# Reordering of the normalisation pipeline across engines, with first weight splits and first products moved ahead of the last normalisation chunk

A Trainium2 kernel in raw Bass, reviewed for correctness before it was run.

## The reference

~~~python
import jax, jax.numpy as jnp
from jax import lax
import numpy as np
D_MODEL = 1024
BATCH = 1
SEQ = 1024
DEPTH = 2
GRID_W = 64
CTX_LEN = 256
Q_BLOCK = 128
ROPE_THETA = 10000.0
EPS = 1e-6
GQA_HEADS = 16
GQA_KV_HEADS = 4
GQA_HEAD_DIM = D_MODEL // GQA_HEADS
GQA_GROUP = GQA_HEADS // GQA_KV_HEADS
MLA_HEADS = 16
MLA_NOPE_DIM = 64
MLA_ROPE_DIM = 32
MLA_V_DIM = 64
MLA_Q_RANK = 384
MLA_KV_RANK = 256
MLA_QK_DIM = MLA_NOPE_DIM + MLA_ROPE_DIM
D_FF = -(-8 * D_MODEL // (3 * 256)) * 256
N_MIXERS = 2
N_A = (DEPTH + 1) // 2
N_B = DEPTH // 2
kernel_name = "hybrid_gqa_mla_prefix_dit"
def rmsnorm(x, g):
    x32 = x.astype(jnp.float32)
    y = x32 * lax.rsqrt(jnp.mean(x32 * x32, axis=-1, keepdims=True) + EPS)
    return (y * g.astype(jnp.float32)).astype(x.dtype)
def modulate(h, shift, scale):
    return h * (1 + scale) + shift
def axial_rope(rows, rot_dim):
    n = rot_dim // 4
    inv = ROPE_THETA ** (-jnp.arange(n, dtype=jnp.float32) / n)
    row = jnp.repeat(jnp.arange(rows, dtype=jnp.float32), GRID_W)
    col = jnp.tile(jnp.arange(GRID_W, dtype=jnp.float32), rows)
    ang = jnp.concatenate([row[:, None] * inv, col[:, None] * inv], axis=-1)
    return jnp.cos(ang), jnp.sin(ang)
def apply_rope(x, cos, sin):
    half = x.shape[-1] // 2
    x32 = x.astype(jnp.float32)
    x1, x2 = x32[..., :half], x32[..., half:]
    c = cos[None, :, None, :]
    s = sin[None, :, None, :]
    return jnp.concatenate([x1 * c - x2 * s, x2 * c + x1 * s], axis=-1).astype(x.dtype)
def attend_blocks(q, k, v, scale):
    B, S, Hkv, G, dq = q.shape
    nb = S // Q_BLOCK
    qb = q.reshape(B, nb, Q_BLOCK, Hkv, G, dq).transpose(1, 0, 2, 3, 4, 5)
    def one(qblk):
        s = jnp.einsum('bqhgd,bthd->bhgqt', qblk, k).astype(jnp.float32) * scale
        p = jax.nn.softmax(s, axis=-1).astype(v.dtype)
        return jnp.einsum('bhgqt,bthd->bqhgd', p, v)
    out = lax.map(one, qb)
    dv = v.shape[-1]
    return out.transpose(1, 0, 2, 3, 4, 5).reshape(B, S, Hkv * G * dv)
def gqa_mixer(h, hc, cos, sin, w_qkv, q_norm, k_norm, w_o, with_ctx_out):
    def project(t):
        B, T, _ = t.shape
        qkv = t @ w_qkv
        q = qkv[..., :GQA_HEADS * GQA_HEAD_DIM].reshape(B, T, GQA_HEADS, GQA_HEAD_DIM)
        k = qkv[..., GQA_HEADS * GQA_HEAD_DIM:(GQA_HEADS + GQA_KV_HEADS) * GQA_HEAD_DIM].reshape(B, T, GQA_KV_HEADS, GQA_HEAD_DIM)
        v = qkv[..., (GQA_HEADS + GQA_KV_HEADS) * GQA_HEAD_DIM:].reshape(B, T, GQA_KV_HEADS, GQA_HEAD_DIM)
        return rmsnorm(q, q_norm), rmsnorm(k, k_norm), v
    B, S, _ = h.shape
    q, k, v = project(h)
    qc, kc, vc = project(hc)
    q = apply_rope(q, cos, sin)
    k = apply_rope(k, cos, sin)
    scale = GQA_HEAD_DIM ** -0.5
    k_all = jnp.concatenate([kc, k], axis=1)
    v_all = jnp.concatenate([vc, v], axis=1)
    y = attend_blocks(q.reshape(B, S, GQA_KV_HEADS, GQA_GROUP, GQA_HEAD_DIM), k_all, v_all, scale) @ w_o
    yc = None
    if with_ctx_out:
        Bc, Tc = hc.shape[0], hc.shape[1]
        yc = attend_blocks(qc.reshape(Bc, Tc, GQA_KV_HEADS, GQA_GROUP, GQA_HEAD_DIM), kc, vc, scale) @ w_o
    return y, yc
def mla_mixer(h, hc, cos, sin, w_in, q_a_norm, q_b, kv_a_norm, kv_b, w_o, with_ctx_out):
    def project(t):
        B, T, _ = t.shape
        a = t @ w_in
        q_a = a[..., :MLA_Q_RANK]
        kv_a = a[..., MLA_Q_RANK:MLA_Q_RANK + MLA_KV_RANK]
        k_rope = a[..., MLA_Q_RANK + MLA_KV_RANK:][:, :, None, :]
        q = (rmsnorm(q_a, q_a_norm) @ q_b).reshape(B, T, MLA_HEADS, MLA_QK_DIM)
        kv = (rmsnorm(kv_a, kv_a_norm) @ kv_b).reshape(B, T, MLA_HEADS, MLA_NOPE_DIM + MLA_V_DIM)
        return q[..., :MLA_NOPE_DIM], q[..., MLA_NOPE_DIM:], kv[..., :MLA_NOPE_DIM], k_rope, kv[..., MLA_NOPE_DIM:]
    def assemble(q_nope, q_rope, k_nope, k_rope):
        q = jnp.concatenate([q_nope, q_rope], axis=-1)
        k = jnp.concatenate([k_nope, jnp.broadcast_to(k_rope, k_nope.shape[:3] + (MLA_ROPE_DIM,))], axis=-1)
        return q, k
    B, S, _ = h.shape
    q_nope, q_rope, k_nope, k_rope, v = project(h)
    q_rope = apply_rope(q_rope, cos, sin)
    k_rope = apply_rope(k_rope, cos, sin)
    q, k = assemble(q_nope, q_rope, k_nope, k_rope)
    qc_nope, qc_rope, kc_nope, kc_rope, vc = project(hc)
    qc, kc = assemble(qc_nope, qc_rope, kc_nope, kc_rope)
    scale = MLA_QK_DIM ** -0.5
    k_all = jnp.concatenate([kc, k], axis=1)
    v_all = jnp.concatenate([vc, v], axis=1)
    y = attend_blocks(q[:, :, :, None, :], k_all, v_all, scale) @ w_o
    yc = None
    if with_ctx_out:
        yc = attend_blocks(qc[:, :, :, None, :], kc, vc, scale) @ w_o
    return y, yc
def swiglu(h, w_gate_up, w_down):
    gu = h @ w_gate_up
    return (jax.nn.silu(gu[..., :D_FF]) * gu[..., D_FF:]) @ w_down
def setup_inputs(seed: int = 0) -> dict:
    key = jax.random.key(seed)
    ks = jax.random.split(key, 24)
    def nrm(k, shape, scale):
        return jax.random.normal(k, shape, jnp.float32) * scale
    D = D_MODEL
    return {
        "x": nrm(ks[0], (BATCH, SEQ, D), 1.0),
        "c": nrm(ks[1], (BATCH, D), 1.0),
        "ctx": nrm(ks[2], (BATCH, CTX_LEN, D), 1.0),
        "c_ctx": nrm(ks[3], (D,), 1.0),
        "norm1": 1.0 + nrm(ks[4], (DEPTH, D), 0.02),
        "norm2": 1.0 + nrm(ks[5], (DEPTH, D), 0.02),
        "w_mod": nrm(ks[6], (DEPTH, D, 6 * D), 0.5 * D ** -0.5),
        "b_mod": nrm(ks[7], (DEPTH, 6 * D), 0.02),
        "w_gate_up": nrm(ks[8], (DEPTH, D, 2 * D_FF), D ** -0.5),
        "w_down": nrm(ks[9], (DEPTH, D_FF, D), D_FF ** -0.5),
        "gqa_w_qkv": nrm(ks[10], (N_A, D, (GQA_HEADS + 2 * GQA_KV_HEADS) * GQA_HEAD_DIM), D ** -0.5),
        "gqa_q_norm": 1.0 + nrm(ks[11], (N_A, GQA_HEAD_DIM), 0.02),
        "gqa_k_norm": 1.0 + nrm(ks[12], (N_A, GQA_HEAD_DIM), 0.02),
        "gqa_w_o": nrm(ks[13], (N_A, GQA_HEADS * GQA_HEAD_DIM, D), (GQA_HEADS * GQA_HEAD_DIM) ** -0.5),
        "mla_w_in": nrm(ks[14], (N_B, D, MLA_Q_RANK + MLA_KV_RANK + MLA_ROPE_DIM), D ** -0.5),
        "mla_q_a_norm": 1.0 + nrm(ks[15], (N_B, MLA_Q_RANK), 0.02),
        "mla_q_b": nrm(ks[16], (N_B, MLA_Q_RANK, MLA_HEADS * MLA_QK_DIM), MLA_Q_RANK ** -0.5),
        "mla_kv_a_norm": 1.0 + nrm(ks[17], (N_B, MLA_KV_RANK), 0.02),
        "mla_kv_b": nrm(ks[18], (N_B, MLA_KV_RANK, MLA_HEADS * (MLA_NOPE_DIM + MLA_V_DIM)), MLA_KV_RANK ** -0.5),
        "mla_w_o": nrm(ks[19], (N_B, MLA_HEADS * MLA_V_DIM, D), (MLA_HEADS * MLA_V_DIM) ** -0.5),
        "final_norm": 1.0 + nrm(ks[20], (D,), 0.02),
    }
def reference(x, c, ctx, c_ctx, norm1, norm2, w_mod, b_mod, w_gate_up, w_down,
              gqa_w_qkv, gqa_q_norm, gqa_k_norm, gqa_w_o,
              mla_w_in, mla_q_a_norm, mla_q_b, mla_kv_a_norm, mla_kv_b, mla_w_o,
              final_norm):
    S = x.shape[1]
    rows = S // GRID_W
    cos_a, sin_a = axial_rope(rows, GQA_HEAD_DIM)
    cos_b, sin_b = axial_rope(rows, MLA_ROPE_DIM)
    sc = jax.nn.silu(c)
    scc = jax.nn.silu(c_ctx)
    xc = ctx
    for i in range(DEPTH):
        last = i == DEPTH - 1
        mod = sc @ w_mod[i] + b_mod[i]
        modc = scc @ w_mod[i] + b_mod[i]
        sh1, s1, g1, sh2, s2, g2 = [m[:, None, :] for m in jnp.split(mod, 6, axis=-1)]
        sh1c, s1c, g1c, sh2c, s2c, g2c = jnp.split(modc, 6, axis=-1)
        h = modulate(rmsnorm(x, norm1[i]), sh1, s1)
        hc = modulate(rmsnorm(xc, norm1[i]), sh1c, s1c)
        j = i // N_MIXERS
        if i % N_MIXERS == 0:
            y, yc = gqa_mixer(h, hc, cos_a, sin_a, gqa_w_qkv[j], gqa_q_norm[j], gqa_k_norm[j], gqa_w_o[j],
                              not last)
        else:
            y, yc = mla_mixer(h, hc, cos_b, sin_b, mla_w_in[j], mla_q_a_norm[j], mla_q_b[j],
                              mla_kv_a_norm[j], mla_kv_b[j], mla_w_o[j], not last)
        x = x + g1 * y
        x = x + g2 * swiglu(modulate(rmsnorm(x, norm2[i]), sh2, s2), w_gate_up[i], w_down[i])
        if not last:
            xc = xc + g1c * yc
            xc = xc + g2c * swiglu(modulate(rmsnorm(xc, norm2[i]), sh2c, s2c), w_gate_up[i], w_down[i])
    return rmsnorm(x, final_norm)
_drawn_inputs = setup_inputs
def setup_inputs(seed=0):
    import zlib
    import numpy as np
    out = dict(_drawn_inputs(seed))
    spreads = {}
    factors = {'ctx': 5.906,
     'norm1': 8.0,
     'norm2': 6.318,
     'gqa_q_norm': 8.0,
     'gqa_k_norm': 8.0,
     'mla_q_a_norm': 8.0,
     'mla_kv_a_norm': 8.0,
     'final_norm': 2.963}
    for name, (base, spread) in spreads.items():
        noise = np.random.default_rng([zlib.crc32(name.encode()), seed]).standard_normal(out[name].shape)
        drawn = base * np.exp(spread * noise) if base else spread * noise
        out[name] = __import__('jax').numpy.asarray(drawn.astype(out[name].dtype))
    for name, factor in factors.items():
        out[name] = (out[name] * factor).astype(out[name].dtype)
    return out
~~~

## The kernel before

This version passed the check below.

Parts that the change does not touch are left out, as marked.

~~~python
from contextlib import ExitStack
import concourse.bass as bass
import numpy as np
from concourse import mybir
F32 = mybir.dt.float32
F32R = mybir.dt.float32r
ALU = mybir.AluOpType
ACT = mybir.ActivationFunctionType
AX_X = mybir.AxisListType.X
P = 128
D = 1024
KD = D // P
CTX = 256
SEQ = 1024
TOK = CTX + SEQ
NKT = TOK // P
DFF = 2816
NFF = DFF // P
HEADS = 16
GQA_HD = 64
GQA_KV = 4
NOPE = 64
ROPE = 32
QK_MLA = NOPE + ROPE
V_DIM = 64
Q_RANK = 384
KV_RANK = 256
W_IN_TILES = 6
GRID_W = 64
EPS = 1e-6
BANK = 512
MOD_COLS = 6 * KD
LAT_CHUNKS = ((256, 512), (768, 512))
ALL_CHUNKS = (LAT_CHUNKS[0], (0, 256), LAT_CHUNKS[1])
def stream_of(chunk):
    return 0 if chunk[0] >= CTX else 1
def semaphores(nc, ctx, tag):
    taken = []
    def sem(name):
        taken.append(nc.alloc_semaphore(tag + name))
# ... lines 41 to 46 left out
def modulation(nc, g, layer):
# ... lines 48 to 50 left out
    with ExitStack() as ctx:
        tag = f"mod{layer}_"
        sb = lambda n, s, d=F32: ctx.enter_context(nc.sbuf_tensor(tag + n, s, d))
        ps = lambda n, s, d=F32: ctx.enter_context(nc.psum_tensor(tag + n, s, d))
# ... lines 55 to 150 left out
class Norm:
    def __init__(self, nc, g, ctx, sem, tag, src, n_k, gain, shift, out_hi, out_lo, chunks, ssq, out_dram=None):
        sb = lambda n, s, d=F32: ctx.enter_context(nc.sbuf_tensor(tag + n, s, d))
# ... lines 154 to 160 left out
        self.sq_ready, self.ssq_done, self.root_ready, self.rinv_ready = (
            sem("norm_sq_ready"), sem("norm_ssq_done"), sem("norm_root_ready"), sem("norm_rinv_ready"))
        self.last = len(chunks) - 1
        self.dve_added, self.pool_added = sem("norm_dve_added"), sem("norm_pool_added")
        self.t_ready, self.hi_ready, self.lo_ready = sem("norm_t_ready"), sem("norm_hi_ready"), sem("norm_lo_ready")
        if out_dram is not None:
            self.stored = [sem(f"norm_stored{j}") for j in range(self.n_t)]
    def wait_ready(self, engine, t0):
# ... lines 169 to 175 left out
    def scalar(self, act, between=()):
        nc, n_k, chunks = self.nc, self.n_k, self.chunks
        def square(ci, k):
            t0, n = chunks[ci]
            if k >= 2:
                self.wait_added(act, ci, max(1, k - 2))
            elif ci:
                self.wait_added(act, ci - 1, n_k - 1)
            nc.scalar.activation(self.squares[:, k % 2, 0:n], self.src[:, k, t0:t0 + n],
                                 ACT.Square).then_inc(self.sq_ready, 1)
        def root(ci):
            n = chunks[ci][1]
            act.wait_ge(self.ssq_done, ci + 1)
            if ci >= 2:
                act.wait_ge(self.t_ready, (ci - 1) * n_k)
            nc.scalar.activation(self.root[:, ci % 2, 0:n], self.ssq[:, ci % 2, 0:n], ACT.Sqrt,
                                 bias=self.g.eps[:, 0:1], scale=1.0 / (n_k * P)).then_inc(self.root_ready, 1)
        def high(ci, k):
            t0, n = chunks[ci]
            s = ci * n_k + k
            act.wait_ge(self.t_ready, s + 1)
            bias = self.shift(k, stream_of(chunks[ci])) if self.shift else 0.0
            nc.scalar.activation(self.out_hi[:, k, t0:t0 + n], self.scaled[:, s % self.n_t, 0:n], ACT.Identity,
                                 bias=bias).then_inc(self.hi_ready, 1)
        for k in range(n_k):
            square(0, k)
        root(0)
        for ci in range(1, self.last):
            for k in range(n_k):
                square(ci, k)
            root(ci)
        for k in range(n_k):
            square(self.last, k)
            if k < len(between):
                between[k]()
            if self.out_dram is None:
                high(0, k)
        root(self.last)
        for piece in between[n_k:]:
            piece()
        for ci in range(1, len(chunks)):
            for k in range(n_k):
                if self.out_dram is None:
                    high(ci, k)
    def tensor(self, pe):
        for ci, (_, n) in enumerate(self.chunks):
            if ci >= 2:
                pe.wait_ge(self.root_ready, ci - 1)
            self.wait_added(pe, ci, self.n_k - 1)
            self.nc.tensor.matmul(self.ssq[:, ci % 2, 0:n], self.g.ones[:, :],
                                  (self.pool_sum if ci else self.dve_sum)[:, 0:n],
                                  start=True, stop=True).then_inc(self.ssq_done, 1)
    def add_squares(self, engine, tensor_tensor, ci, total, added):
        n = self.chunks[ci][1]
        if ci > 1:
            engine.wait_ge(self.ssq_done, ci)
        for k in range(1, self.n_k):
            engine.wait_ge(self.sq_ready, ci * self.n_k + k + 1)
            if k > 1:
                self.wait_added(engine, ci, k - 1)
            first = self.squares[:, 0, 0:n] if k == 1 else total[:, 0:n]
            tensor_tensor(total[:, 0:n], first, self.squares[:, k % 2, 0:n], ALU.add).then_inc(added, 1)
    def gpsimd(self, pool, between=None):
        for ci in range(1, len(self.chunks)):
            if between and ci == self.last:
                between()
            self.add_squares(pool, self.nc.gpsimd.tensor_tensor, ci, self.pool_sum, self.pool_added)
    def vector(self, dve):
        nc, n_k, n_t, chunks = self.nc, self.n_k, self.n_t, self.chunks
        def lo_of(s):
            ci, k = divmod(s, n_k)
            t0, n = chunks[ci]
            dve.wait_ge(self.hi_ready, s + 1)
            hi = self.out_hi[:, k, t0:t0 + n].bitcast(F32)
            lo = self.out_lo[:, k, t0:t0 + n]
# ... lines 251 to 257 left out
        for ci, (t0, n) in enumerate(chunks):
            dve.wait_ge(self.root_ready, ci + 1)
            nc.vector.reciprocal(self.root[:, ci % 2, 0:n], self.root[:, ci % 2, 0:n]).then_inc(self.rinv_ready, 1)
            dve.wait_ge(self.rinv_ready, ci + 1)
            for k in range(n_k):
                s = ci * n_k + k
                if self.out_dram is not None and s >= n_t:
                    dve.wait_ge(self.stored[s % n_t], 16 * (s // n_t))
                if self.out_dram is None and s >= n_t:
                    dve.wait_ge(self.lo_ready, s - n_t + 1)
                nc.vector.scalar_tensor_tensor(
                    self.scaled[:, s % n_t, 0:n], self.src[:, k, t0:t0 + n], self.gain(k, stream_of(chunks[ci])),
                    self.root[:, ci % 2, 0:n], ALU.mult, ALU.mult).then_inc(self.t_ready, 1)
                if self.out_dram is None and s >= 2:
                    lo_of(s - 2)
        if self.out_dram is None:
            for s in range(max(0, len(chunks) * n_k - 2), len(chunks) * n_k):
                lo_of(s)
    def sync(self, sp):
        n_k, n_t, chunks = self.n_k, self.n_t, self.chunks
        for s in range(len(chunks) * n_k):
            ci, k = divmod(s, n_k)
            t0, n = chunks[ci]
            sp.wait_ge(self.t_ready, s + 1)
            sp.dma_start(self.out_dram[k * P:(k + 1) * P, t0 - CTX:t0 - CTX + n],
                         self.scaled[:, s % n_t, 0:n]).then_inc(self.stored[s % n_t], 16)
        for j in range(n_t):
            sp.wait_ge(self.stored[j], 16 * len(range(j, len(chunks) * n_k, n_t)))
def final_norm(nc, g, tag, src, n_k, gain, chunks, out_dram):
    with ExitStack() as ctx:
        sem = semaphores(nc, ctx, tag)
        ssq = ctx.enter_context(nc.psum_tensor(tag + "ssq", [P, 2, BANK], F32))
        norm = Norm(nc, g, ctx, sem, tag, src, n_k, gain, None, None, None, chunks, ssq, out_dram)
        block = ctx.enter_context(nc.Block(no_gpsimd_drain=True))
        @block.scalar
        def _(act):
            norm.scalar(act)
        @block.gpsimd
        def _(pool):
            norm.gpsimd(pool)
        @block.tensor
        def _(pe):
# ... lines 300 to 306 left out
class Split:
    def __init__(self, nc, ctx, tag, n_k, sem, slots=2):
        self.nc, self.n_k, self.slots = nc, n_k, slots
        width = n_k * P
        self.raw = ctx.enter_context(nc.sbuf_tensor(tag + "w_raw", [P, slots, width], F32))
        self.hi = ctx.enter_context(nc.sbuf_tensor(tag + "w_hi", [P, slots, width], F32R))
        self.lo = ctx.enter_context(nc.sbuf_tensor(tag + "w_lo", [P, slots, width], F32R))
# ... lines 314 to 316 left out
    def passes(self, slot, k, x_hi, x_lo):
        w_hi, w_lo = (x[:, slot, k * P:(k + 1) * P] for x in (self.hi, self.lo))
        return ((w_hi, x_hi), (w_hi, x_lo), (w_lo, x_hi))
    def high(self, slot):
        return self.nc.scalar.copy(self.hi[:, slot, :], self.raw[:, slot, :]).then_inc(self.hi_done, 1)
    def low(self, slot):
# ... lines 323 to 325 left out
def project(nc, g, tag, w_dram, src_hi, src_lo, n_k, n_tiles, chunks, mode, dst, scale=1.0, gains=None,
# ... lines 327 to 333 left out
    with ExitStack() as ctx:
        sb = lambda n, s, d=F32: ctx.enter_context(nc.sbuf_tensor(tag + n, s, d))
        ps = lambda n, s, d=F32: ctx.enter_context(nc.psum_tensor(tag + n, s, d))
# ... lines 337 to 365 left out
        def run(engine, stages, before=None):
            top = max(lag for _, lag in stages)
            def body(i, first=False, last=False):
                for b in range(per):
                    if before:
# ... lines 371 to 442 left out
        def _(act):
            if normed:
                act.sem_inc(root_done, 1)
            def split(i, u):
                act.wait_ge(w.loaded[u], 16 * i + 16)
                act.wait_ge(acc_done, per * i + n_c * (u + 1))
                w.high(u)
            def square(i, b):
                u, c = divmod(b, n_c)
                n = chunks[c][1]
                act.wait_ge(acc_done, per * i + b + 1 + per)
                nc.scalar.activation(squares[:, b % 2, 0:n], acc[:, u, c, 0:n], ACT.Square).then_inc(sq_done, 1)
            def take_root(i, b):
                n = chunks[b % n_c][1]
                act.wait_ge(ssq_done, per * i + b + 1)
                nc.scalar.activation(root[:, b % 2, 0:n], aux[:, 0, 0:n], ACT.Sqrt, bias=g.eps[:, 0:1],
                                     scale=1.0 / GQA_HD).then_inc(root_done, 1)
            def high(i, b):
                u, c = divmod(b, n_c)
                n = chunks[c][1]
# ... lines 463 to 469 left out
            def first_splits():
                split(0, 0)
                split(0, 1)
            def before(i, b, first, last):
                if b == 0 and not first:
                    split(i, 1)
                if b == n_c and not last:
                    split(i + 1, 0)
            if norm:
                norm.scalar(act, between=[lambda u=u: split(0, u) for u in range(2)])
            else:
                split(0, 0)
                split(0, 1)
            run(act, [(square, 0), (take_root, 1)] * normed + [(high, 2 if rotated else 0)], before)
        @block.gpsimd
        def _(pool):
            pool.sem_inc(w.lo_done, 2)
            def split(i, u):
                pool.wait_ge(w.hi_done, 2 * i + u + 1)
                w.low(u)
            def cosine(i, b):
                t0, n = chunks[b % n_c]
                pool.wait_ge(base_done, per * i + b + 1 + per)
                nc.gpsimd.tensor_tensor(with_cos[:, b % 2, 0:n], base[:, b % 2, 0:n], cos[:, t0:t0 + n],
                                        ALU.mult).then_inc(cos_done, 1)
            def add(i, b):
                n = chunks[b % n_c][1]
                pool.wait_ge(cos_done, per * i + b + 1)
                pool.wait_ge(sin_done, per * i + b + 2)
                nc.gpsimd.tensor_tensor(whole[:, b % 2, 0:n], with_cos[:, b % 2, 0:n],
                                        with_sin[:, b % 2, 0:n], ALU.add).then_inc(whole_done, 1)
            def low(i, b):
                n = chunks[b % n_c][1]
                pool.wait_ge(hi_done, per * i + b + 1)
                nc.gpsimd.tensor_tensor(lo_out[:, b % n_out, 0:n], whole[:, b % 2, 0:n],
                                        hi_out[:, b % n_out, 0:n].bitcast(F32), ALU.subtract).then_inc(lo_done, 1)
                pool.wait_ge(lo_done, per * i + b + 1)
            if norm:
                norm.gpsimd(pool)
            split(0, 0)
            split(0, 1)
            def before(i, b, first, last):
                if b in (n_c - 1, per - 1) and not last:
                    split(i + 1, b // n_c)
            run(pool, [(cosine, 0), (low, 1), (add, 0)] * rotated or [(lambda i, b: None, 0)], before)
        @block.vector
        def _(dve):
            dve.sem_inc(acc_free, per)
            if rotated:
                dve.sem_inc(sin_done, 1)
            def make_base(i, b):
                u, c = divmod(b, n_c)
                n = chunks[c][1]
                if normed:
                    dve.wait_ge(root_done, per * i + b + 2)
                    nc.vector.reciprocal(rinv[:, b % 2, 0:n], root[:, b % 2, 0:n]).then_inc(rinv_done, 1)
                    dve.wait_ge(rinv_done, per * i + b + 1)
                    nc.vector.scalar_tensor_tensor(base[:, b % 2, 0:n], acc[:, u, c, 0:n],
# ... lines 528 to 549 left out
def accumulate(nc, g, tag, w_dram, src_hi, src_lo, n_k, n_tiles, chunks, dst, gate=None, whole=None,
# ... lines 551 to 554 left out
    with ExitStack() as ctx:
        sem = semaphores(nc, ctx, tag)
        w = Split(nc, ctx, tag, n_k, sem)
        acc = ctx.enter_context(nc.psum_tensor(tag + "acc", [P, 2, 3, BANK], F32))
        acc_done, added = sem("acc_done"), sem("added")
        src_high, src_low = sem("src_high"), sem("src_low")
        t_first = min(t0 for t0, _ in chunks)
        n_bodies_first = 1 if whole is not None or make_norm else 0
        if make_norm:
            ssq = ctx.enter_context(nc.psum_tensor(tag + "ssq", [P, 2, BANK], F32))
# ... lines 565 to 570 left out
        def latest_place(u, c):
            return max(tiles_outside(u, c), chunks_outside(u, c)) if norm else tiles_outside(u, c)
        @block.sync
        def _(sp):
            with sp.Fori(0, n_bodies) as i:
                for u in range(2):
                    sp.wait_ge(w.lo_done, 2 * i + u + 1)
# ... lines 578 to 580 left out
        def _(act):
            def split(i, u):
                act.wait_ge(w.loaded[u], 16 * i + 16)
                act.wait_ge(acc_done, per * i + latest_place(u, n_c - 1) + 1)
                w.high(u)
            if whole is not None:
                for k in range(n_k):
                    nc.scalar.copy(src_hi[:, k, t_first:TOK], whole[:, k, t_first:TOK]).then_inc(src_high, 1)
                    if k < 2:
                        split(0, k)
            if norm:
                norm.scalar(act, between=[lambda u=u: split(0, u) for u in range(2)])
            with act.Fori(n_bodies_first, n_bodies) as i:
                for u in range(2):
                    split(i, u)
        @block.gpsimd
        def _(pool):
            pool.sem_inc(w.lo_done, 2)
            if norm:
                norm.gpsimd(pool)
            with pool.Fori(0, n_bodies) as i:
                for u in range(2):
                    pool.wait_ge(w.hi_done, 2 * i + u + 1)
                    w.low(u)
        @block.tensor
        def _(pe):
            pe.sem_inc(acc_done, per)
            def products(i, u, c, ks=range(n_k)):
                t0, n = chunks[c]
                if c == 0 and ks[0] == 0:
                    pe.wait_ge(w.lo_done, 2 * i + u + 3)
                if ks[0] == 0:
                    pe.wait_ge(added, per * i + latest_place(u, c) + 1)
                for k in ks:
                    for j, (a, x) in enumerate(w.passes(u, k, src_hi[:, k, t0:t0 + n], src_lo[:, k, t0:t0 + n])):
                        last = nc.tensor.matmul(acc[:, u, c, 0:n], a, x, start=(k == 0 and j == 0),
                                                stop=(k == n_k - 1 and j == 2))
                if ks[-1] == n_k - 1:
                    last.then_inc(acc_done, 1)
            def body(i):
                for u in range(2):
                    for c in range(n_c):
                        products(i, u, c)
            if whole is not None:
                for k in range(n_k):
                    pe.wait_ge(src_low, k + 1)
                    for c in range(n_c):
                        products(0, 0, c, [k])
                for c in range(n_c):
                    products(0, 1, c)
            elif norm:
                norm.tensor(pe)
                for c in range(n_c):
                    norm.wait_ready(pe, chunks[c][0])
                    for u in range(2):
                        products(0, u, c)
            with pe.Fori(n_bodies_first, n_bodies) as i:
                body(i)
        @block.vector
        def _(dve):
            dve.sem_inc(added, per)
            if norm:
                norm.vector(dve)
            if whole is not None:
                for k in range(n_k):
                    dve.wait_ge(src_high, k + 1)
# ... lines 647 to 658 left out
            if norm:
                for c in range(n_c):
                    for u in range(2):
                        add(0, u, c, chunks_outside(u, c))
            with dve.Fori(1 if norm else 0, n_bodies) as i:
                for u in range(2):
                    for c in range(n_c):
                        add(i, u, c, tiles_outside(u, c))
def values(nc, g, tag, w_dram, src_hi, src_lo, n_k, n_tiles, dst, make_norm=None):
    n_c = len(ALL_CHUNKS)
    per = 2 * n_c
    n_bodies = n_tiles // 2
    groups = ((0, 4), (4, 4), (8, 2))
    n_g = len(groups)
    with ExitStack() as ctx:
        sb = lambda n, s, d=F32: ctx.enter_context(nc.sbuf_tensor(tag + n, s, d))
# ... lines 675 to 678 left out
        acc = ctx.enter_context(nc.psum_tensor(tag + "acc", [P, 2, 3, BANK], F32))
        turned_ps = ctx.enter_context(nc.psum_tensor(tag + "turned", [P, 2, BANK], F32))
# ... lines 681 to 686 left out
        def _(sp):
# ... lines 688 to 701 left out
            if n_bodies > 1:
                with sp.Fori(0, n_bodies - 1) as i:
                    load(i + 1)
                    store(i)
# ... lines 706 to 708 left out
        def run(engine, first_half, second_half):
            first_half(0, 0)
            if n_bodies > 1:
                with engine.Fori(0, n_bodies - 1) as i:
                    first_half(i, 1)
                    second_half(i, 0)
                    first_half(i + 1, 0)
                    second_half(i, 1)
            first_half(n_bodies - 1, 1)
            second_half(n_bodies - 1, 0)
            second_half(n_bodies - 1, 1)
        @block.gpsimd
        def _(pool):
            pool.sem_inc(w.lo_done, 2)
            if norm:
                norm.gpsimd(pool)
            with pool.Fori(0, n_bodies) as i:
                for u in range(2):
                    pool.wait_ge(w.hi_done, 2 * i + u + 1)
                    w.low(u)
        @block.tensor
        def _(pe):
            def main(i, u):
                pe.wait_ge(w.lo_done, 2 * i + u + 3)
                for c, (t0, n) in enumerate(ALL_CHUNKS):
                    pe.wait_ge(copied, per * i + n_c * u + c + 1)
                    if norm:
                        norm.wait_ready(pe, t0)
                    for k in range(n_k):
                        for j, (a, x) in enumerate(
                                w.passes(u, k, src_hi[:, k, t0:t0 + n], src_lo[:, k, t0:t0 + n])):
                            last = nc.tensor.matmul(acc[:, u, c, 0:n], a, x, start=(k == 0 and j == 0),
                                                    stop=(k == n_k - 1 and j == 2))
                    last.then_inc(acc_done, 1)
            def turn(i, u):
# ... lines 744 to 757 left out
        def _(act):
            def split(i, u):
                act.wait_ge(w.loaded[u], 16 * i + 16)
                act.wait_ge(acc_done, per * i + n_c * (u + 1))
                w.high(u)
            def high(i, u):
                for q, (k0, m) in enumerate(groups):
                    if q == 0:
# ... lines 766 to 768 left out
            if norm:
                norm.scalar(act, between=[lambda u=u: split(0, u) for u in range(2)])
            else:
                split(0, 0)
# ... lines 773 to 798 left out
def attention(nc, g, tag, load_q, load_k, load_v, rows, passes, o_t):
    n_bodies = HEADS // 2
    CTX_PIECE = 2
# ... lines 802 to 810 left out
    with ExitStack() as ctx:
        sb = lambda n, s, d=F32: ctx.enter_context(nc.sbuf_tensor(tag + n, s, d))
        ps = lambda n, s, d=F32: ctx.enter_context(nc.psum_tensor(tag + n, s, d))
# ... lines 814 to 956 left out
        def _(dve):
            def row_max(i, un, q, c):
# ... lines 959 to 962 left out
                else:
                    dve.wait_ge(lat_scored, 2 * m + c + 1)
                    scores = lat_ps[:, q % 2, c, :]
                nc.vector.tensor_reduce(max_parts[:, q % 2, c:c + 1], scores, AX_X, ALU.max).then_inc(max_part, 1)
                if c == CTX_PIECE:
                    dve.wait_ge(max_part, 3 * m + 3)
# ... lines 969 to 996 left out
        def _(act):
# ... lines 998 to 1002 left out
            def lat_exponent(i, un, q):
                act.wait_ge(max_done, 16 * i + 4 * un + q + 1)
                nc.scalar.activation(prob_tile(un, q)[:, CTX:TOK], lat_ps[:, q % 2].rearrange("p c n -> p (c n)"),
                                     ACT.Exp, bias=neg_max[:, un % 2, q:q + 1],
                                     accum_out=total_parts[:, un % 2, q, 0:1]).then_inc(lat_exp, 1)
            def high(i, un, k):
                act.wait_ge(pv_step, 40 * i + 10 * un + k + 1)
                act.wait_ge(turned, 40 * i + 10 * un + k + 1)
# ... lines 1011 to 1035 left out
        def _(pool):
# ... lines 1037 to 1041 left out
            def finish(i, un):
                t0 = CTX + BANK * (un % 2)
                pool.wait_ge(o_read, 4 * i + un + 1 + 1)
                out = o_t[:, bass.ds(i, 1), t0:t0 + BANK].rearrange("p a n -> p (a n)")
                nc.gpsimd.tensor_tensor(out, o_a[:, un % 2, :], o_b[:, un % 2, :], ALU.add).then_inc(o_added, 1)
            def body(i, more, units=whole_body):
                def step(un, k, turns):
# ... lines 1049 to 1058 left out
def context_attention(nc, g, tag, load_q, load_k, load_v, o_t):
    group = HEADS // GQA_KV
    n_t = 2 * group
    with ExitStack() as ctx:
        sb = lambda n, s, d=F32: ctx.enter_context(nc.sbuf_tensor(tag + n, s, d))
        ps = lambda n, s, d=F32: ctx.enter_context(nc.psum_tensor(tag + n, s, d))
# ... lines 1065 to 1161 left out
        def _(act):
            def exponents(r):
                act.wait_ge(max_done, r + 1)
                for q in range(n_t):
                    nc.scalar.activation(prob[:, r % 2, q, :], s_ps[:, q, :], ACT.Exp, bias=neg_max[:, r % 2, q:q + 1],
                                         accum_out=total[:, r % 2, q:q + 1]).then_inc(exp_done, 1)
            def high(e):
                if e >= 2:
                    act.wait_ge(weighed, e - 1)
# ... lines 1171 to 1209 left out
def mlp(nc, g, tag, w_gu, w_down, src_hi, src_lo, chunks, dst, gate, make_norm):
    n_c = len(chunks)
    n_bodies = NFF // 2
    n_w = 3
    n_gu = 2 * n_c
    n_dn = KD * n_c
    with ExitStack() as ctx:
        sb = lambda n, s, d=F32: ctx.enter_context(nc.sbuf_tensor(tag + n, s, d))
        ps = lambda n, s, d=F32: ctx.enter_context(nc.psum_tensor(tag + n, s, d))
        sem = semaphores(nc, ctx, tag)
        w = Split(nc, ctx, tag, KD, sem, slots=n_w)
        a_hi = sb("a_hi", [P, 2, TOK], F32R)
        a_lo = sb("a_lo", [P, 2, TOK], F32R)
# ... lines 1223 to 1233 left out
        def _(sp):
            with sp.Fori(0, n_bodies) as i:
                for t in range(6):
                    sp.wait_ge(w.lo_done, 6 * i + t + 1)
                    src = w_gu[bass.ds(4 * i + t, 1)] if t < 4 else w_down[bass.ds(2 * i + t - 4, 1)]
                    sp.dma_start(w.raw[:, t % n_w, :], src.rearrange("a p n -> p (a n)")
                                 ).then_inc(w.loaded[t % n_w], 16)
        @block.gpsimd
        def _(pool):
            pool.sem_inc(w.lo_done, n_w)
            norm.gpsimd(pool)
            with pool.Fori(0, n_bodies) as i:
                for t in range(6):
                    pool.wait_ge(w.hi_done, 6 * i + t + 1)
                    w.low(t % n_w)
        @block.tensor
        def _(pe):
            pe.sem_inc(u_done, n_gu)
            pe.sem_inc(d_done, n_dn)
            norm.tensor(pe)
            with pe.Fori(0, n_bodies) as i:
                together = [(t, c) for c in range(n_c) for t in (0, 1)]
                for t, c in together + [(t, c) for t in (2, 3) for c in range(n_c)]:
                    j, up = divmod(t, 2)
                    t0, n = chunks[c]
                    bank, done, free = (u_ps, u_done, prod_done) if up else (g_ps, g_done, silu_done)
                    if c == 0:
                        pe.wait_ge(w.lo_done, 6 * i + t + 1 + n_w)
                    pe.wait_ge(free, n_gu * i + n_c * j + c + 1)
                    norm.wait_ready(pe, t0)
                    for k in range(KD):
                        for m, (a, x) in enumerate(
                                w.passes(t % n_w, k, src_hi[:, k, t0:t0 + n], src_lo[:, k, t0:t0 + n])):
                            last = nc.tensor.matmul(bank[:, c, 0:n], a, x, start=(k == 0 and m == 0),
                                                    stop=(k == KD - 1 and m == 2))
                    last.then_inc(done, 1)
                pe.wait_ge(w.lo_done, 6 * i + 6 + n_w)
                for c, (t0, n) in enumerate(chunks):
                    pe.wait_ge(a_low, n_gu * i + n_c + c + 1 + 2)
                    for m in range(KD):
                        e = c * KD + m
                        pe.wait_ge(added, n_dn * i + e + 1)
                        for j in range(2):
                            for q, (a, x) in enumerate(
                                    w.passes(1 + j, m, a_hi[:, j, t0:t0 + n], a_lo[:, j, t0:t0 + n])):
                                last = nc.tensor.matmul(d_ps[:, e % 2, 0:n], a, x, start=(j == 0 and q == 0),
                                                        stop=(j == 1 and q == 2))
                        last.then_inc(d_done, 1)
        @block.scalar
        def _(act):
            def body(i, first=False):
                last_use = ((u_done, n_gu * i + n_gu), (d_done, n_dn * i + n_dn), (d_done, n_dn * i + n_dn),
                            (g_done, n_gu * i + n_c), (u_done, n_gu * i + n_c + n_gu), (g_done, n_gu * i + n_gu))
                def split(t):
                    act.wait_ge(w.loaded[t % n_w], 32 * i + 16 * (t // n_w + 1))
                    act.wait_ge(*last_use[t])
                    w.high(t % n_w)
                def activate(j):
                    for c, (_, n) in enumerate(chunks):
                        act.wait_ge(prod_done, n_gu * i + n_c * j + c + 1)
                        act.wait_ge(g_done, n_gu * i + n_c * j + c + 1)
                        nc.scalar.activation(silu[:, c, 0:n], g_ps[:, c, 0:n], ACT.Silu).then_inc(silu_done, 1)
                def high(j):
                    for c, (t0, n) in enumerate(chunks):
                        act.wait_ge(prod_done, n_gu * i + n_c * j + c + 1 + n_c)
                        nc.scalar.copy(a_hi[:, j, t0:t0 + n], prod[:, (n_c * j + c) % 2, 0:n]).then_inc(a_high, 1)
                if first:
                    norm.scalar(act, between=[lambda t=t: split(t) for t in range(n_w)])
                else:
                    for t in range(n_w):
                        split(t)
                activate(0)
                split(3)
                high(0)
                split(4)
                activate(1)
                split(5)
                high(1)
            body(0, first=True)
            with act.Fori(1, n_bodies) as i:
                body(i)
        @block.vector
        def _(dve):
# ... lines 1317 to 1320 left out
            norm.vector(dve)
            with dve.Fori(0, n_bodies) as i:
                def multiply(e):
                    c = e % n_c
# ... lines 1325 to 1346 left out
def rotate_rows(nc, g, tag, src, turn, cos, sin, out_dram):
    n_c = len(ALL_CHUNKS)
    with ExitStack() as ctx:
        sb = lambda n, s, d=F32: ctx.enter_context(nc.sbuf_tensor(tag + n, s, d))
# ... lines 1351 to 1353 left out
        turned_ps = ctx.enter_context(nc.psum_tensor(tag + "turned", [P, 3, BANK], F32))
# ... lines 1355 to 1364 left out
        def _(pool):
            nc.gpsimd.tensor_tensor(with_cos[:, :], src, cos[:, :], ALU.mult).then_inc(cos_done, 1)
        @block.vector
        def _(dve):
# ... lines 1369 to 1382 left out
        def _(sp):
            sp.wait_ge(lo_done, 1)
            for part, tile in ((0, hi), (1, lo)):
                sp.dma_start(out_dram[part], tile[0:ROPE, :].bitcast(F32)).then_inc(stored, 16)
            sp.wait_ge(stored, 32)
def fetch(nc, tag, pairs):
    with ExitStack() as ctx:
# ... lines 1390 to 1392 left out
        def _(sp):
            for dst, src in pairs:
                sp.dma_start(dst, src).then_inc(loaded, 16)
            sp.wait_ge(loaded, 16 * len(pairs))
class Globals:
    pass
def flat(ap):
    return ap.rearrange("a p n -> p (a n)")
def dit_kernel(nc, a, out):
# ... lines 1402 to 1404 left out
    def dram(name, shape):
        scratch[name] = nc.dram_tensor(name, shape, F32, kind="Internal").ap()
        return scratch[name]
    with ExitStack() as ctx:
        sb = lambda n, s, d=F32: ctx.enter_context(nc.sbuf_tensor(n, s, d))
# ... lines 1410 to 1430 left out
        setup_done, silu_done, silu_high = (
            nc.alloc_semaphore(n) for n in ("setup_done", "silu_done", "silu_high"))
        with nc.Block(no_gpsimd_drain=True) as block:
# ... lines 1434 to 1444 left out
            def _(act):
                nc.scalar.activation(silu_c[:, :, :], c_t[:, :, :], ACT.Silu).then_inc(silu_done, 1)
                act.wait_ge(silu_done, 1)
                nc.scalar.copy(g.silu_parts[:, :, 0:2], silu_c[:, :, :]).then_inc(silu_high, 1)
        def mod(split):
            return lambda k, s: flat_column(g.mod_t, split * KD + k, s)
        def flat_column(table, col, s):
            return table[:, bass.ds(col, 1), s:s + 1].rearrange("p a b -> p (a b)")
        def attention_output(layer):
            octx = ExitStack()
            return octx.enter_context(nc.sbuf_tensor(f"o{layer}", [P, KD, TOK], F32)), octx
# ... lines 1456 to 1461 left out
        with ExitStack() as hctx:
            h_hi = hctx.enter_context(nc.sbuf_tensor("h0_hi", [P, KD, TOK], F32R))
            h_lo = hctx.enter_context(nc.sbuf_tensor("h0_lo", [P, KD, TOK], F32R))
            values(nc, g, "v0_", a["w_v0"], h_hi, h_lo, KD, 2, v0, norm_of(
                "n01_", x_t, KD, lambda k, s: g.gain1[:, k, s:s + 1], mod(0), h_hi, h_lo, ALL_CHUNKS))
            with ExitStack() as rctx:
                cos = rctx.enter_context(nc.sbuf_tensor("cos64", [P, TOK], F32))
                sin = rctx.enter_context(nc.sbuf_tensor("sin64", [P, TOK], F32))
                turn64 = rctx.enter_context(nc.sbuf_tensor("turn64", [P, P], F32))
                g.head_ones = rctx.enter_context(nc.sbuf_tensor("head_ones", [P, P], F32))
# ... lines 1472 to 1487 left out
        def out_and_mlp(layer, o_t, o_ctx, w_o, w_gu, w_down, chunks):
            with o_ctx:
                o_hi = o_ctx.enter_context(nc.sbuf_tensor(f"o{layer}_hi", [P, KD, TOK], F32R))
                o_lo = o_ctx.enter_context(nc.sbuf_tensor(f"o{layer}_lo", [P, KD, TOK], F32R))
                accumulate(nc, g, f"wo{layer}_", w_o, o_hi, o_lo, KD, KD, chunks, x_t, mod(2), whole=o_t)
            with ExitStack() as hctx:
                h_hi = hctx.enter_context(nc.sbuf_tensor(f"m{layer}_hi", [P, KD, TOK], F32R))
                h_lo = hctx.enter_context(nc.sbuf_tensor(f"m{layer}_lo", [P, KD, TOK], F32R))
# ... lines 1496 to 1506 left out
        with ExitStack() as lctx:
            low_rank = lctx.enter_context(nc.sbuf_tensor("low_rank", [P, W_IN_TILES, TOK], F32))
            with ExitStack() as hctx:
                h_hi = hctx.enter_context(nc.sbuf_tensor("h1_hi", [P, KD, TOK], F32R))
                h_lo = hctx.enter_context(nc.sbuf_tensor("h1_lo", [P, KD, TOK], F32R))
# ... lines 1512 to 1514 left out
            q_hi = lctx.enter_context(nc.sbuf_tensor("q_hi", [P, 3, TOK], F32R))
            q_lo = lctx.enter_context(nc.sbuf_tensor("q_lo", [P, 3, TOK], F32R))
            kv_hi = lctx.enter_context(nc.sbuf_tensor("kv_hi", [P, 2, TOK], F32R))
            kv_lo = lctx.enter_context(nc.sbuf_tensor("kv_lo", [P, 2, TOK], F32R))
            cos = lctx.enter_context(nc.sbuf_tensor("cos32", [P, TOK], F32))
            sin = lctx.enter_context(nc.sbuf_tensor("sin32", [P, TOK], F32))
            turn32 = lctx.enter_context(nc.sbuf_tensor("turn32", [P, P], F32))
# ... lines 1522 to 1553 left out
def rope_tables(rot_dim):
# ... lines 1555 to 1558 left out
    col = np.tile(np.arange(GRID_W, dtype=np.float32), rows)
# ... lines 1560 to 1563 left out
    return np.tile(cos, (2 * P // rot_dim, 1)), np.tile(sin, (2 * P // rot_dim, 1))
# ... lines 1565 to 1572 left out
def kernel(**inputs):
# ... lines 1574 to 1576 left out
    arrays = {
# ... lines 1578 to 1587 left out
        "qk_gain": np.stack([np.tile(v["gqa_q_norm"][0], 2), np.tile(v["gqa_k_norm"][0], 2)], axis=-1),
# ... lines 1589 to 1609 left out
    arrays["pair_sum"] = np.tile(np.eye(2, dtype=np.float32), (2, 1))
# ... lines 1611 to 1617 left out
    aps = {name: nc.dram_tensor(f"in_{name}", x.shape, mybir.dt.from_np(x.dtype), kind="ExternalInput").ap()
           for name, x in arrays.items()}
    out = nc.dram_tensor("out_t", (D, SEQ), F32, kind="ExternalOutput").ap()
# ... lines 1621 to 1624 left out
~~~

## The change

The change makes the first normalised chunk available sooner, so the tensor engine can start its products while later chunks are still being normalised. ScalarE now runs the squares of chunk `ci + 1` in step with the high parts of chunk `ci`, and VectorE finishes each chunk's low parts before turning to the next chunk. GpSimd splits the first weight tiles before it adds squares. In `accumulate` and `mlp`, the tensor engine holds back the last chunk's sum of squares until the products of the first chunk are issued.

~~~diff
--- before.py
+++ after.py
@@ -199,27 +199,22 @@
                                  bias=bias).then_inc(self.hi_ready, 1)
         for k in range(n_k):
             square(0, k)
         root(0)
-        for ci in range(1, self.last):
+        for piece in between:
+            piece()
+        for ci in range(len(chunks)):
             for k in range(n_k):
-                square(ci, k)
-            root(ci)
-        for k in range(n_k):
-            square(self.last, k)
-            if k < len(between):
-                between[k]()
-            if self.out_dram is None:
-                high(0, k)
-        root(self.last)
-        for piece in between[n_k:]:
-            piece()
-        for ci in range(1, len(chunks)):
-            for k in range(n_k):
+                if ci < self.last:
+                    square(ci + 1, k)
                 if self.out_dram is None:
                     high(ci, k)
-    def tensor(self, pe):
+            if ci < self.last:
+                root(ci + 1)
+    def tensor(self, pe, last=None):
         for ci, (_, n) in enumerate(self.chunks):
+            if last is not None and last != (ci == self.last):
+                continue
             if ci >= 2:
                 pe.wait_ge(self.root_ready, ci - 1)
             self.wait_added(pe, ci, self.n_k - 1)
             self.nc.tensor.matmul(self.ssq[:, ci % 2, 0:n], self.g.ones[:, :],
@@ -234,12 +229,10 @@
             if k > 1:
                 self.wait_added(engine, ci, k - 1)
             first = self.squares[:, 0, 0:n] if k == 1 else total[:, 0:n]
             tensor_tensor(total[:, 0:n], first, self.squares[:, k % 2, 0:n], ALU.add).then_inc(added, 1)
-    def gpsimd(self, pool, between=None):
+    def gpsimd(self, pool):
         for ci in range(1, len(self.chunks)):
-            if between and ci == self.last:
-                between()
             self.add_squares(pool, self.nc.gpsimd.tensor_tensor, ci, self.pool_sum, self.pool_added)
     def vector(self, dve):
         nc, n_k, n_t, chunks = self.nc, self.n_k, self.n_t, self.chunks
         def lo_of(s):
@@ -267,13 +260,13 @@
                     dve.wait_ge(self.lo_ready, s - n_t + 1)
                 nc.vector.scalar_tensor_tensor(
                     self.scaled[:, s % n_t, 0:n], self.src[:, k, t0:t0 + n], self.gain(k, stream_of(chunks[ci])),
                     self.root[:, ci % 2, 0:n], ALU.mult, ALU.mult).then_inc(self.t_ready, 1)
-                if self.out_dram is None and s >= 2:
+                if self.out_dram is None and k >= 2:
                     lo_of(s - 2)
-        if self.out_dram is None:
-            for s in range(max(0, len(chunks) * n_k - 2), len(chunks) * n_k):
-                lo_of(s)
+            if self.out_dram is None:
+                for k in range(n_k - 2, n_k):
+                    lo_of(ci * n_k + k)
     def sync(self, sp):
         n_k, n_t, chunks = self.n_k, self.n_t, self.chunks
         for s in range(len(chunks) * n_k):
             ci, k = divmod(s, n_k)
@@ -503,12 +496,12 @@
                 pool.wait_ge(hi_done, per * i + b + 1)
                 nc.gpsimd.tensor_tensor(lo_out[:, b % n_out, 0:n], whole[:, b % 2, 0:n],
                                         hi_out[:, b % n_out, 0:n].bitcast(F32), ALU.subtract).then_inc(lo_done, 1)
                 pool.wait_ge(lo_done, per * i + b + 1)
+            split(0, 0)
+            split(0, 1)
             if norm:
                 norm.gpsimd(pool)
-            split(0, 0)
-            split(0, 1)
             def before(i, b, first, last):
                 if b in (n_c - 1, per - 1) and not last:
                     split(i + 1, b // n_c)
             run(pool, [(cosine, 0), (low, 1), (add, 0)] * rotated or [(lambda i, b: None, 0)], before)
@@ -595,14 +588,18 @@
                     split(i, u)
         @block.gpsimd
         def _(pool):
             pool.sem_inc(w.lo_done, 2)
-            if norm:
-                norm.gpsimd(pool)
-            with pool.Fori(0, n_bodies) as i:
+            def body(i):
                 for u in range(2):
                     pool.wait_ge(w.hi_done, 2 * i + u + 1)
                     w.low(u)
+            body(0)
+            if norm:
+                norm.gpsimd(pool)
+            if n_bodies > 1:
+                with pool.Fori(1, n_bodies) as i:
+                    body(i)
         @block.tensor
         def _(pe):
             pe.sem_inc(acc_done, per)
             def products(i, u, c, ks=range(n_k)):
@@ -628,10 +625,12 @@
                         products(0, 0, c, [k])
                 for c in range(n_c):
                     products(0, 1, c)
             elif norm:
-                norm.tensor(pe)
+                norm.tensor(pe, last=False)
                 for c in range(n_c):
+                    if c == 1:
+                        norm.tensor(pe, last=True)
                     norm.wait_ready(pe, chunks[c][0])
                     for u in range(2):
                         products(0, u, c)
             with pe.Fori(n_bodies_first, n_bodies) as i:
@@ -719,14 +718,18 @@
             second_half(n_bodies - 1, 1)
         @block.gpsimd
         def _(pool):
             pool.sem_inc(w.lo_done, 2)
-            if norm:
-                norm.gpsimd(pool)
-            with pool.Fori(0, n_bodies) as i:
+            def body(i):
                 for u in range(2):
                     pool.wait_ge(w.hi_done, 2 * i + u + 1)
                     w.low(u)
+            body(0)
+            if norm:
+                norm.gpsimd(pool)
+            if n_bodies > 1:
+                with pool.Fori(1, n_bodies) as i:
+                    body(i)
         @block.tensor
         def _(pe):
             def main(i, u):
                 pe.wait_ge(w.lo_done, 2 * i + u + 3)
@@ -1240,28 +1243,34 @@
                                  ).then_inc(w.loaded[t % n_w], 16)
         @block.gpsimd
         def _(pool):
             pool.sem_inc(w.lo_done, n_w)
-            norm.gpsimd(pool)
-            with pool.Fori(0, n_bodies) as i:
+            def body(i, first=False):
                 for t in range(6):
+                    if first and t == n_w:
+                        norm.gpsimd(pool)
                     pool.wait_ge(w.hi_done, 6 * i + t + 1)
                     w.low(t % n_w)
+            body(0, first=True)
+            with pool.Fori(1, n_bodies) as i:
+                body(i)
         @block.tensor
         def _(pe):
             pe.sem_inc(u_done, n_gu)
             pe.sem_inc(d_done, n_dn)
-            norm.tensor(pe)
-            with pe.Fori(0, n_bodies) as i:
+            def body(i, first=False):
                 together = [(t, c) for c in range(n_c) for t in (0, 1)]
                 for t, c in together + [(t, c) for t in (2, 3) for c in range(n_c)]:
                     j, up = divmod(t, 2)
                     t0, n = chunks[c]
                     bank, done, free = (u_ps, u_done, prod_done) if up else (g_ps, g_done, silu_done)
                     if c == 0:
                         pe.wait_ge(w.lo_done, 6 * i + t + 1 + n_w)
                     pe.wait_ge(free, n_gu * i + n_c * j + c + 1)
-                    norm.wait_ready(pe, t0)
+                    if first and (t, c) == (0, 1):
+                        norm.tensor(pe, last=True)
+                    if first:
+                        norm.wait_ready(pe, t0)
                     for k in range(KD):
                         for m, (a, x) in enumerate(
                                 w.passes(t % n_w, k, src_hi[:, k, t0:t0 + n], src_lo[:, k, t0:t0 + n])):
                             last = nc.tensor.matmul(bank[:, c, 0:n], a, x, start=(k == 0 and m == 0),
@@ -1278,8 +1287,12 @@
                                     w.passes(1 + j, m, a_hi[:, j, t0:t0 + n], a_lo[:, j, t0:t0 + n])):
                                 last = nc.tensor.matmul(d_ps[:, e % 2, 0:n], a, x, start=(j == 0 and q == 0),
                                                         stop=(j == 1 and q == 2))
                         last.then_inc(d_done, 1)
+            norm.tensor(pe, last=False)
+            body(0, first=True)
+            with pe.Fori(1, n_bodies) as i:
+                body(i)
         @block.scalar
         def _(act):
             def body(i, first=False):
                 last_use = ((u_done, n_gu * i + n_gu), (d_done, n_dn * i + n_dn), (d_done, n_dn * i + n_dn),
~~~

## The check

The check is the build for the chip, then a run in the instruction-level simulator with its race detector on. The run must end, and the outputs must be finite and agree with the reference within bounds. The ways it can end:

A. it passes
B. a data race: two accesses to the same memory (SBUF, PSUM or DRAM) that nothing orders, a PSUM bank conflict among them
C. a semaphore race: a wait that different increments can meet, or an increment or clear that is not ordered with a wait and can change what the wait sees
D. deadlock or hang: instructions wait on each other for ever, whether the build finds the cycle, the simulator stops, or the run times out
E. NaN or inf turns up in an output or on the way
F. wrong values: finite, but they differ from the reference by more than the check allows
G. a read of memory that was never written or still holds another tile's data, or an access out of bounds
H. the build refuses the kernel: no space, an operand or instruction that the hardware rules do not allow, or a check of the builder such as low-precision accumulation
I. the chip stops the program with an error

## The review, before the run

The change alters program order on four engines and leaves the arithmetic alone. Deadlock is therefore the first risk, and lost ordering between engines the second.

**ScalarE against GpSimd.** ScalarE now runs `root(0)`, then the `between` splits, then `square(ci + 1, k)` paired with `high(ci, k)`. GpSimd now waits for the splits (`hi_done`) before `norm.gpsimd`. The splits come before every `square(1, k)`, and `root(0)` needs only `ssq_done >= 1`, which comes from VectorE's adds through PE. The splits' waits on `acc_done`, or on `u_done` and `d_done`, are met by the opening `sem_inc` calls. In the old order too, for `n_k` of 3 or 8, the splits ran before the last chunk's squares were finished. No cycle.

**ScalarE against VectorE.** `high(0, k)` needs `t_ready >= k + 1`. A scaled tile with `s >= n_t` needs `lo_ready >= s - n_t + 1`, and for `k >= 2` `lo_of(s - 3)` is the latest low part issued before it. The old order had the same lag, so `n_t` must already be at least 3. The new tail `for k in range(n_k - 2, n_k)` issues the chunk's last two low parts before the wait for the next root. This is needed, because `root(ci + 1)` now follows all of chunk `ci`'s highs, and those never wait for a later root. For `n_k` of 2, 3 or 8 the low parts still come in order of `s`, each once, so counts on `lo_ready` keep their meaning.

**`squares` slots.** `square(ci, 0)` and `square(ci, 1)` wait for all `n_k - 1` adds of the previous chunk. Later ones wait for `max(1, k - 2)` adds, which covers the last reader of slot `k % 2`. Safe.

**`pool_sum`.** Chunk 2 waits for `ssq_done >= 2`. With three chunks, `norm.tensor(pe, last=False)` issues matmuls 0 and 1 ahead of any product, so this is met. With two chunks only matmul 0 is early and GpSimd has no such wait.

**PE's delayed last sum.** The filter `last != (ci == self.last)` gives {0, 1} then {2}, or {0} then {1}. Chunk 0 products need `lo_ready >= n_k`, which does not depend on the last sum. Matmul 2 reuses `ssq` slot 0 after `root_ready >= 1`. In `mlp` it is issued at `(0, 1)`, before `(2, 0)` needs `silu_done` from a ScalarE that must first pass `root(last)`. No cycle.

**PSUM.** In `accumulate`, six `acc` banks and two `ssq` banks are separate. In `mlp`, `g_ps`, `u_ps` and `d_ps` fill eight banks at three chunks, so `ssq` must share. The allocation is not shown. `d_ps` has the matching two-bank shape, and its first product waits on `a_low`, behind `norm.vector` and hence behind `root(last)`. Sharing `g_ps` or `u_ps` would let the last sum overwrite a chunk 0 product. This place deserves the least trust.

**Weight slots.** A reload of `raw` waits for `lo_done`, a rewrite of `hi` waits for PE's completion counts, and a rewrite of `lo` waits for `hi_done`. GpSimd's first body plus `Fori(1, n_bodies)` gives the same tile sequence as before. For `mlp`, lows 0 to 2 bring `lo_done` to 6, as `(2, 0)` requires. Low 3 follows the norm and waits for `hi_done >= 4`. In `values` the loop is guarded for one body, and PE waits for GpSimd's last add.

**Dropped `wait_ready` in later `mlp` bodies.** The first body waits for every chunk, and PE runs in order. Safe.

**Residual update.** VectorE writes `x_t` only after `norm.vector`, and the last root follows the last squares through `pool_added` and `ssq_done`. Safe.

**`final_norm`.** It has no highs or `between` pieces and uses `last=None`, so all sums are issued. Safe.

**Build and numerics.** No shown caller passes the removed `between` argument of `gpsimd`. Shapes, dtypes and allocations are unchanged, and each sum is formed in the same order.

Chances: A 88%, B 3%, C 2%, D 4%, E 0.5%, F 1.5%, G 0.3%, H 0.5%, I 0.2%.

Forecast: A

## The result

The version passed the check.

## An earlier try

An earlier version of this change deadlocked:

~~~text
DeadlockException: Deadlock detected!
simulate(): machine quiescent with 53 timeline(s) still parked — deadlock:
  core 0 I-15122: parked on SemWait { wait: SyncWait { sync_type: semaphore, id: 106, ant_name: Some("mlp1_w_hi_done"), wait_mode: sem_ge_imm, wait_value: Some(4), wait_reg: None }, receive_overhead_ns: 35 }
  core 0 I-15124: parked on DeviceAcquire { device: Engine { engine: Pool, component: WAIT_STAGE }, role: OTHER, parts: DeviceParts { mask: 65535, mode: 0 } }
  core 0 I-15126: parked on DeviceAcquire { device: Engine { engine: Pool, component: WAIT_STAGE }, role: OTHER, parts: DeviceParts { mask: 65535, mode: 0 } }
  core 0 I-15128: parked on DeviceAcquire { device: Engine { engine: Pool, component: WAIT_STAGE }, role: OTHER, parts: DeviceParts { mask: 65535, mode: 0 } }
  core 0 I-15169: parked on DeviceAcquire { device: Engine { engine: PE, component: WAIT_STAGE }, role: OTHER, parts: DeviceParts { mask: 65535, mode: 0 } }
  core 0 I-15169: parked on SemWait { wait: SyncWait { sync_type: semaphore, id: 124, ant_name: Some("mlp1_norm_lo_ready"), wait_mode: sem_ge_imm, wait_value: Some(8), wait_reg: None }, receive_overhead_ns: 29 }
[cut]
~~~

From that version to this one:

~~~diff
--- before.py
+++ after.py
@@ -255,23 +255,23 @@
             for k in range(n_k):
                 s = ci * n_k + k
                 if self.out_dram is not None and s >= n_t:
                     dve.wait_ge(self.stored[s % n_t], 16 * (s // n_t))
                 if self.out_dram is None and s >= n_t:
                     dve.wait_ge(self.lo_ready, s - n_t + 1)
                 nc.vector.scalar_tensor_tensor(
                     self.scaled[:, s % n_t, 0:n], self.src[:, k, t0:t0 + n], self.gain(k, stream_of(chunks[ci])),
                     self.root[:, ci % 2, 0:n], ALU.mult, ALU.mult).then_inc(self.t_ready, 1)
-                if self.out_dram is None and s >= 2:
+                if self.out_dram is None and k >= 2:
                     lo_of(s - 2)
-        if self.out_dram is None:
-            for s in range(max(0, len(chunks) * n_k - 2), len(chunks) * n_k):
-                lo_of(s)
+            if self.out_dram is None:
+                for k in range(n_k - 2, n_k):
+                    lo_of(ci * n_k + k)
     def sync(self, sp):
         n_k, n_t, chunks = self.n_k, self.n_t, self.chunks
         for s in range(len(chunks) * n_k):
             ci, k = divmod(s, n_k)
             t0, n = chunks[ci]
             sp.wait_ge(self.t_ready, s + 1)
             sp.dma_start(self.out_dram[k * P:(k + 1) * P, t0 - CTX:t0 - CTX + n],
                          self.scaled[:, s % n_t, 0:n]).then_inc(self.stored[s % n_t], 16)
         for j in range(n_t):
~~~

## Which parts matter

Each of these was run through the same check:

- the change without its part at lines 271 to 510 (from `if self.out_dram is None and s >= 2:`) of the kernel before: deadlocked ("DeadlockException: Deadlock detected! / simulate(): machine quiescent with 53 timeline(s) still parked — deadlock: /   core 0 I-15122: parked on SemWait { wait: SyncWait { sync_type: semaphore, id: 106, ant_name: Some("mlp1_w_hi_done"), wait_mode: sem_ge_imm, wait_value: Some(4), wait_reg: None }, receive_overhead_ns: 35 }")
- the change without its part at lines 1253 to 1282 (from `norm.tensor(pe)`) of the kernel before: passed the check

## Why

The riskiest place is the pair of VectorE's tail and PE's delayed sum in `mlp`. The earlier try and both runs with a part left out bear on it.

**What the tail does.** In code order, VectorE first issues chunk 0's scaled tiles and its low parts. The low part of `s - 2` follows tile `s`, so with `n_k` of 8 the loop over `k` issues low parts 0 to 5. The new tail, `for k in range(n_k - 2, n_k):`, adds 6 and 7. Only then comes the next chunk's `dve.wait_ge(self.root_ready, ci + 1)`.

**The earlier try.** It lacked that tail, so low parts 6 and 7 of chunk 0 came after the wait for `root_ready` at 2. On PE with two chunks, `norm.tensor(pe, last=False)` issues only sum 0. The chunk 0 products follow, each behind `norm.wait_ready(pe, t0)`, and sum 1 comes later, at `if first and (t, c) == (0, 1):`.

PE therefore waited for `mlp1_norm_lo_ready` at 8 while only six low parts could have been issued. VectorE, which held the other two, waited for the second root. ScalarE issues that root only after `act.wait_ge(self.ssq_done, ci + 1)`, and the sum it needs stood behind PE's wait.

The tool printed PE's wait with the value 8. It also printed GpSimd at `mlp1_w_hi_done` 4, which is `low` of tile 3, after `norm.gpsimd(pool)`; GpSimd had passed its additions. The VectorE and ScalarE waits lie in the cut part or were not printed, so those two links come from the code.

**Three chunks.** There `last=False` issues sums 0 and 1, so the second root arrives and VectorE goes on to low parts 6 and 7. This fits a stop in `mlp1` and not earlier. That `mlp1` gets two chunks is inferred from `LAT_CHUNKS` and the stop; the call is left out.

**The runs.** The diff from the earlier try to this version is the tail alone, with the change from `s >= 2` to `k >= 2` that goes with it, and it decides. Leaving out lines 271 to 510 deadlocked with the same first line; that part also holds the split order in `project`. Leaving out PE's reordering in `mlp` passed, so the delay is not needed for a correct result.

**Place of the last sum.** `norm.tensor(pe, last=True)` stands before `norm.wait_ready(pe, t0)` of chunk 1. With the two swapped and two chunks, PE would wait for low parts that need the very sum behind its wait. Not run.

**GpSimd in `mlp`.** `if first and t == n_w:` puts the additions after low parts 0 to 2, whose high parts ScalarE makes as `between` pieces. One tile later, GpSimd would wait for `hi_done` at 4. ScalarE gives that in `split(3)`, after `norm.scalar`, whose `square(1, 2)` waits for GpSimd's first addition of chunk 1. That would be a cycle. Not run.

**`pool_sum`.** Chunk 2's additions wait with `engine.wait_ge(self.ssq_done, ci)` for sum 1. It is issued before any product, so the held sum is never the one GpSimd needs.

**`squares`.** `self.wait_added(act, ci, max(1, k - 2))` covers the last reader of slot `k % 2`, and a new chunk waits for all additions of the one before.

**Not settled.** The bank that `ssq` uses in `mlp` is left out. The pass shows that the detector found no unordered access there, not which line orders it. Reverting the delay in `accumulate`, or the tail together with all PE delays, was not run.

## On a chip

By the Trainium skill's "PSUM — Partial Sum Buffer", two engines in one bank and quadrant at the same time raise `PSUM_COLLISION` on the chip, even at disjoint columns. The pass saw no such conflict, but the placing of `ssq` in `mlp` is left out, so this cannot be closed from the code shown. Nothing shown tells how the new overlap runs in time on a chip.

## The review in hindsight

The forecast was right. The deciding step was: "Chunk 0 products need `lo_ready >= n_k`, which does not depend on the last sum." That is exactly what the earlier try lacked.

The reason given for the tail was wrong, however. The review said it is needed "because `root(ci + 1)` now follows all of chunk `ci`'s highs". Those highs wait for `t_ready`. VectorE gives all eight of chunk 0 before it waits for the second root, and tile 7 needs only `8 - n_t` low parts, five for the `n_t` of 3 that the review took as the least. ScalarE's order alone closes no cycle.

The tail is needed because PE holds back the last sum while it waits for all low parts of chunk 0. With two chunks the held sum is the second, which VectorE needs for its next root. The two passages stood in separate paragraphs and were never joined. Counting the low parts issued before `dve.wait_ge(self.root_ready, ci + 1)`, six without the tail against the eight that PE wants, would have shown the dependence.

The doubt about the PSUM bank of `ssq` was fair, since the allocation is left out. The check reported nothing there.

## What to carry to other kernels

When one engine's step is moved behind a wait, list everything that feeds the wait and check that none of it comes, in its own engine's order, after something that needs the moved step. A software-pipelined tail that spills into the next trip can carry such a dependence, as it did here: count what has been issued before the trip's first wait. Do the count for each number of chunks, because here "all but the last" meant two sums with three chunks and one sum with two, and the earlier try stopped in `mlp1`, taken here to be the two-chunk case.
